# A change to a kernel

A Trainium2 kernel in raw Bass. Each change is traced through the code before it is run; then its result is given, and at the end why.

## The inputs

From the reference program:

~~~python
D_MODEL = 1024
BATCH = 1
SEQ = 512
DEPTH = 2
DEC_BATCH = 8
DEC_SEQ = 8
PAST_LEN = 4096
PAGE_SIZE = 128
D_MIX = D_MODEL
LRU_WIDTH = D_MIX // 4
LRU_BLOCKS = 4
LRU_BLOCK_W = LRU_WIDTH // LRU_BLOCKS
LRU_CONV_W = 4
LRU_C = 8.0
SC_WIDTH = D_MIX // 4
SC_CONV_W = 3
MLA_HEADS = 8
QK_NOPE = 64
QK_ROPE = 32
V_HEAD = (D_MIX - LRU_WIDTH - SC_WIDTH) // MLA_HEADS
Q_LORA = 256
KV_LORA = 128
ROPE_THETA = 10000.0
Q_BLOCK = 128
SM_SCALE = (QK_NOPE + QK_ROPE) ** -0.5
N_IN = 2 * LRU_WIDTH + 3 * SC_WIDTH + Q_LORA + KV_LORA + QK_ROPE
N_GROUPS = 4
EXPERTS_PER_GROUP = 4
N_EXPERTS = N_GROUPS * EXPERTS_PER_GROUP
TOP_K = 2
D_FF_EXPERT = D_MODEL // 4
ALPHA = (2 * DEPTH) ** 0.25
BETA = (8 * DEPTH) ** -0.25
LN_EPS = 1e-5
RMS_EPS = 1e-6
kernel_name = "hymba_rglru_sconv_mla_hmoe_step"
~~~

The reference program's inputs, by name, type and shape:

~~~text
x_prompt: float32 [1, 512, 1024]
x_sample: float32 [8, 8, 1024]
cache_ckv: float32 [2, 320, 128, 128]
cache_krope: float32 [2, 320, 128, 32]
state_lru_h: float32 [2, 8, 256]
state_lru_conv: float32 [2, 8, 3, 256]
state_sconv: float32 [2, 8, 2, 256]
page_table: int32 [8, 32]
w_in: float32 [2, 1024, 1696]
lru_conv_w: float32 [2, 4, 256]
lru_conv_b: float32 [2, 256]
lru_gate_x_w: float32 [2, 4, 64, 64]
lru_gate_x_b: float32 [2, 256]
lru_gate_a_w: float32 [2, 4, 64, 64]
lru_gate_a_b: float32 [2, 256]
lru_lambda: float32 [2, 256]
sc_conv_w: float32 [2, 3, 256]
q_norm_g: float32 [2, 256]
kv_norm_g: float32 [2, 128]
w_uq: float32 [2, 256, 768]
w_uk: float32 [2, 128, 8, 64]
w_uv: float32 [2, 128, 8, 64]
w_out: float32 [2, 1024, 1024]
ln_mix_g: float32 [2, 1024]
ln_mix_b: float32 [2, 1024]
router_group_w: float32 [2, 1024, 4]
router_group_b: float32 [2, 4]
router_expert_w: float32 [2, 1024, 16]
router_expert_b: float32 [2, 16]
w_gate: float32 [2, 16, 1024, 256]
w_up: float32 [2, 16, 1024, 256]
w_down: float32 [2, 16, 256, 1024]
ln_ffn_g: float32 [2, 1024]
ln_ffn_b: float32 [2, 1024]
~~~

## The kernel

This version passes the check below. Parts that the changes do not touch are left out, as marked.

~~~python
from contextlib import ExitStack
import numpy as np
import concourse.bass as bass
from concourse import mybir
F32 = mybir.dt.float32
I32 = mybir.dt.int32
ALU = mybir.AluOpType
ACT = mybir.ActivationFunctionType
AX = mybir.AxisListType.X
P = 128
D = 1024
DEPTH = 2
SEQ = 512
NB = 8
NS = 8
NTOK = SEQ + NB * NS
TILES = 5
HALF = NTOK // 2
KC = D // P
# ... lines 20 to 23 left out
PAST, PAGE = 4096, 128
# ... lines 25 to 28 left out
NE, FF = 16, 256
C = 128
SCALE = QK ** -0.5
ALPHA = (2 * DEPTH) ** 0.25
LN_EPS, RMS_EPS = 1e-5, 1e-6
MORE = (NTOK - 1) // C
ORDER = [0, 1, 2, 4, 3]
EARLY = 3
# ... lines 37 to 41 left out
LP = 604
# ... lines 43 to 50 stand in the diff
LOADS = [10, 9, 9, 9, 10, 10]
# ... lines 52 to 57 left out
def rows(t):
    return P if t < 4 else NTOK - SEQ
def cols(t):
    return slice(P * t, P * t + rows(t))
# ... lines 62 to 68 left out
class Own:
    def __init__(self, eng, sem, base=0):
        self.eng, self.sem, self.base, self.n = eng, sem, base, 0
    def __call__(self, ins):
        self.n += 1
        ins.then_inc(self.sem, 1)
    def settle(self):
        self.eng.wait_ge(self.sem, self.base + self.n)
    def link(self, ins):
        self(ins)
        self.settle()
def build(nc, a, o):
    ctx = ExitStack()
    with ctx:
# ... lines 83 to 94 stand in the diff
        scattered2 = ctx.enter_context(nc.semaphore("scattered2"))
        g_loaded = [ctx.enter_context(nc.semaphore(f"g_loaded{i}")) for i in range(4)]
        per_layer = {}
        def sem(name, signals):
            s = ctx.enter_context(nc.semaphore(name))
            per_layer[s.num] = signals
# ... lines 101 to 107 stand in the diff
        conv_ready, gate_made, gate_taken = sem("conv_ready", 2), sem("gate_made", 4), sem("gate_taken", 4)
# ... lines 109 to 121 left out
        idx_ready = sem("idx_ready", 1)
# ... lines 123 to 130 stand in the diff
        y_made, y_taken = sem("y_made", 5), sem("y_taken", 5)
# ... lines 132 to 141 stand in the diff
        ye_stored = [sem("ye_stored0", 16 * 8), sem("ye_stored1", 16 * 8)]
# ... lines 143 to 147 left out
        X = sb("X", [P, TILES, D])
# ... lines 149 to 154 left out
        KRT = sb("KRT", [ROPE, NTOK])
        wq_mem = sb("wq_mem", [P, 2 * D])
# ... lines 157 to 167 stand in the diff
        first_row = sb("first_row", [P, 1])
        idx_f = sb("idx_f", [P, NB * CHUNKS])
# ... lines 170 to 177 left out
        PS = ctx.enter_context(nc.psum_tensor("PS", [P, 8, 512], F32))
        xT = xt_mem[:, :].rearrange("p (c t) -> p c t", c=KC)
# ... lines 180 to 189 left out
        ln_rows = wq_mem[:, :].rearrange("p (a n) -> p a n", a=2)
        ident = const[:, C_ID:C_ID + P]
        tri = const[:, C_TRI:C_TRI + P]
        ones = const[:, C_ONE:C_ONE + P]
# ... lines 194 to 198 left out
        limits = const[:, C_LIM:C_LIM + MORE]
        pri = const[:, C_PRI:C_PRI + NE]
# ... lines 201 to 206 stand in the diff
            assert at[0] <= 17800, at[0]
            return arena[:, at[0] - n:at[0]]
        def v3(ap, k):
            return ap.rearrange("p (a b) -> p a b", a=k)
        PT = v3(take(TILES * 416), TILES)
# ... lines 212 to 244 left out
        xe_at = at[0]
        XE = v3(take(2 * D), 2)
        XET = take(2 * D).rearrange("p (b k n) -> p b k n", b=2, k=KC)
# ... lines 248 to 253 stand in the diff
        rt_at = [g_at]
# ... lines 255 to 260 left out
        GE, EL, EQ, POSF, DG = r5(4), r5(NE), r5(NE), r5(NE), r5(5)
        MM = r_take(3 * TILES * NE).rearrange("p (k t e) -> p k t e", k=3, t=TILES)
# ... lines 263 to 275 left out
        BN = sb("BN", [P, 2, 16])
        LSUM = sb("LSUM", [P, 4, NH])
        RL = sb("RL", [P, 4, NH])
        eps = sb("eps", [P, 3])
# ... lines 280 to 296 left out
        def lay(ap, l):
            sub = ap[bass.ds(l, 1)]
            names = "bcdef"[:len(ap.shape) - 1]
            return sub.rearrange(f"a {names[0]} {' '.join(names[1:])} -> (a {names[0]}) {' '.join(names[1:])}")
# ... lines 301 to 308 left out
        def load_params(eng, l):
            eng.dma_start(par[:, :, :], lay(a["par"], l)).then_inc(par_loaded, 16)
            eng.dma_start(gatew[:, :, :, :], lay(a["gatew"], l)).then_inc(par_loaded, 16)
            eng.dma_start(kvg[:, :], lay(a["kvg"], l).partition_broadcast(P)).then_inc(par_loaded, 16)
            eng.dma_start(w_ukT[:, :, :], lay(a["w_ukT"], l)).then_inc(par_loaded, 16)
# ... lines 314 to 326 stand in the diff
                sp.dma_start(slab(n % RING), lay(a["w_in"], l)[:, n, :]).then_inc(ring_loaded[n % RING], 16)
            for n in range(RING):
                w_in_load(0, n)
            for l in range(DEPTH):
                def w_out_load(n):
                    sp.dma_start(w_outs[n], lay(a["w_out"], l)[:, n, :]).then_inc((ring_loaded[5], wo_loaded, wo_loaded, ring_loaded[4])[n], 16)
# ... lines 333 to 341 left out
                sp.dma_start(slab(0), lay(a["w_in"], l)[:, 6, :]).then_inc(ring_loaded[0], 16)
                if l == 0:
                    sp.wait_ge(zero_ready, 1)
                    sp.dma_start(xs.rearrange("(p k) (j n) -> p (k j) n", p=P, n=256),
                                 zero[:, :].unsqueeze(1).to_broadcast([P, SLOTS // P * 4, 256])).then_inc(xs_zeroed, 16)
                    sp.dma_start(ys[NE * C:SLOTS, :].rearrange("(p k) (j n) -> p (k j) n", p=P, n=256),
                                 zero[:, :].unsqueeze(1).to_broadcast([P, OVER * C // P * 4, 256])).then_inc(xs_zeroed, 16)
                sp.wait_ge(norm_ready, count(l, norm_ready, TILES + 1))
                sp.dma_start(lay(o["ckv_p"], l).rearrange("b (t p) r -> p (b t) r", p=P), CKV[:, 0:4, :]).then_inc(out_stored, 16)
                sp.dma_start(lay(o["kr_p"], l).rearrange("b (t p) r -> p (b t) r", p=P), KR[:, 0:4, :]).then_inc(out_stored, 16)
                sp.dma_start(lay(o["ckv_s"], l).rearrange("b s r -> (b s) r"), CKV[0:64, 4, :]).then_inc(out_stored, 16)
                sp.dma_start(lay(o["kr_s"], l).rearrange("b s r -> (b s) r"), KR[0:64, 4, :]).then_inc(out_stored, 16)
# ... lines 354 to 359 left out
                    sp.dma_start(dst, ST2[at0:at0 + n, :]).then_inc(out_stored, 16)
# ... lines 361 to 366 stand in the diff
                for i in range(4):
# ... lines 368 to 376 left out
                sp.dma_start(ln_rows, lay(a["ln_mix"], l).partition_broadcast(P)).then_inc(ln_loaded, 16)
# ... lines 378 to 387 left out
                def xe_load(e, q):
                    sp.dma_start(XE[:, q, :], xs.rearrange("(e s) d -> e s d", s=C)[bass.ds(e, 1)].rearrange("e s d -> (e s) d")
                                 ).then_inc(xe_loaded[q], 16)
                def ye_store(e, q):
                    sp.wait_ge(ye_act, count(l, ye_act, e + 1))
                    sp.wait_ge(ye_dve, count(l, ye_dve, e + 1))
                    sp.sem_inc(held, 1)
                    sp.dma_start(ys.rearrange("(e s) d -> e s d", s=C)[bass.ds(e, 1)].rearrange("e s d -> (e s) d"),
                                 YE[:, q, :]).then_inc(ye_stored[q], 16)
                def moe_step(e, q, load_x=True, load_gu=True, load_dn=True):
                    if load_x:
                        sp.wait_ge(xet_made, count(l, xet_made, 2 * e + 2))
                        sp.sem_inc(held, 1)
                        xe_load(e + 2, q)
                    if load_gu:
                        sp.wait_ge(gu_made, count(l, gu_made, e + 1))
                        sp.sem_inc(held, 1)
                        for k in range(2):
                            expert_load(e + 2, 3 * q + k, k)
                    if load_dn:
                        sp.wait_ge(dn_made, count(l, dn_made, 2 * e))
                        sp.sem_inc(held, 1)
# ... lines 410 to 416 stand in the diff
# ... lines 417 to 424 left out
                sp.wait_ge(scattered2, l * (16 * 2 * EARLY) + 16 * 2 * EARLY)
                sp.sem_inc(held, 1)
# ... lines 427 to 522 left out
        def _(act):
            own = Own(act, act_own)
            for l in range(DEPTH):
# ... lines 526 to 555 left out
                act.activation(RST, SSQ, ACT.Sqrt, bias=eps[:, 0:1]).then_inc(rms_ready, 1)
# ... lines 557 to 559 left out
                def fm_copy(m):
                    act.wait_ge(fm_made, count(l, fm_made, m + 1))
                    j = m % 2
                    if m >= 6:
                        f = ACT.Gelu_apprx_tanh if m < 8 else ACT.Copy
                        act.activation(catT[:, m - 6, 0:HALF], PS[:, m % 2, 0:HALF], f)
                        act.activation(catT[:, m - 6, HALF:NTOK], PS[:, 2 + m % 2, 0:HALF], f).then_inc(fm_act, 1)
                    else:
                        act.activation(z_pad[:, j, 2:2 + HALF], PS[:, m % 2, 0:HALF], ACT.Copy)
                        act.activation(z_pad[:, j, 2 + HALF:2 + SEQ], PS[:, 2 + m % 2, 0:SEQ - HALF], ACT.Copy)
# ... lines 570 to 576 stand in the diff
# ... lines 577 to 674 left out
                for n in range(1, HALVES + 1):
                    for g in range(4):
                        ptd_copy(4 * (n - 1) + g)
                    if n == HALVES:
# ... lines 679 to 685 stand in the diff
                        o0_copy(n - 1)
                def norm(p):
                    r = rows(ORDER[p])
                    act.wait_ge(var_ready, count(l, var_ready, p + 1))
                    act.activation(BN[0:r, p % 2, 14:15], BN[0:r, p % 2, 13:14], ACT.Sqrt, bias=eps[0:r, 1:2]).then_inc(std_ready, 1)
                def x1_copy(p):
                    t = ORDER[p]
                    for half in range(2):
                        act.wait_ge(x1_made, count(l, x1_made, 2 * p + half + 1))
# ... lines 695 to 701 stand in the diff
                act.wait_ge(yc_made, count(l, yc_made, 1))
                act.activation(catT[0:64, 4:8, SEQ:NTOK], v3(PS[0:64, 5, 0:256], 4), ACT.Copy).then_inc(yc_act, 1)
# ... lines 704 to 707 left out
                x1_copy(2)
# ... lines 709 to 717 stand in the diff
                    act.wait_ge(xet_made, count(l, xet_made, 2 * e + 1))
                    act.activation(XET[:, q, 0:4, :], v3(PS[:, 0, :], 4), ACT.Copy).then_inc(xet_act, 1)
                def silu(e, q):
                    act.wait_ge(gu_made, count(l, gu_made, e + 1))
                    act.activation(SG[:, q, :], PS[:, 2 + q, 0:2 * C], ACT.Silu).then_inc(silu_ready, 1)
# ... lines 723 to 745 left out
                with act.If(n_over > 0):
                    with act.Fori(0, n_over) as i:
# ... lines 748 to 750 left out
                        act.activation(SG[:, 0, :], PS[:, 2, 0:2 * C], ACT.Silu).then_inc(ov_act[l], 1)
# ... lines 752 to 754 left out
            for t in range(TILES):
                act.wait_ge(var_ready, 2 * TILES * DEPTH - TILES + t + 1)
                act.activation(BN[0:rows(t), t % 2, 14:15], BN[0:rows(t), t % 2, 13:14], ACT.Sqrt, bias=eps[0:rows(t), 2:3]
# ... lines 758 to 775 stand in the diff
# ... lines 776 to 786 left out
                dve.sem_inc(ssq_ready, 1)
# ... lines 788 to 795 left out
# ... lines 796 to 802 stand in the diff
                    own(dve.tensor_scalar(PT[0:r, t, 0:QL], PT[0:r, t, 0:QL], RST[0:r, 2 * t:2 * t + 1], None, ALU.mult))
                    dve.scalar_tensor_tensor(out=CKV[0:r, t, :], in0=PT[0:r, t, QL:QL + R], scalar=RST[0:r, 2 * t + 1:2 * t + 2],
                                             in1=kvg[0:r, :], op0=ALU.mult, op1=ALU.mult).then_inc(norm_ready, 1)
                own.settle()
                dve.sem_inc(norm_ready, 1)
                dve.wait_ge(table_loaded, l * 16 + 16)
# ... lines 809 to 957 left out
                def max_d(n):
                    j, hf = n // 2, n % 2
# ... lines 960 to 966 stand in the diff
                    dve.wait_ge(dnm_ready, count(l, dnm_ready, 2 * j + 2))
                    dve.wait_ge(nmn_ready, count(l, nmn_ready, 1))
                    dve.tensor_reduce(NSD[:, j:j + 1], NM3[:, :, j], AX, ALU.min).then_inc(ns_ready, 1)
                def combine(j):
# ... lines 971 to 974 left out
                    own.link(dve.reciprocal(LD[:, j:j + 1], LD[:, j:j + 1]))
# ... lines 976 to 982 stand in the diff
# ... lines 983 to 1015 left out
                def stats(v, q):
                    bn = BN[0:v.shape[0], q, :]
# ... lines 1018 to 1020 left out
                def gain(n, v, t, q):
                    r = rows(t)
                    bn = BN[0:r, q, :]
# ... lines 1024 to 1026 left out
                    dve.scalar_tensor_tensor(out=X[0:r, t, :], in0=v, scalar=bn[:, 15:16], in1=ln_rows[0:r, 1, :], op0=ALU.mult, op1=ALU.add
                                             ).then_inc(x_ready, 1)
                def residual(p):
                    t = ORDER[p]
                    r = rows(t)
                    dve.wait_ge(y_made, count(l, y_made, p + 1))
                    if t == 4:
                        for q in range(2):
                            part = X[0:64, 4, 512 * q:512 * q + 512]
                            ins = dve.scalar_tensor_tensor(out=part, in0=part, scalar=ALPHA, in1=PS[64 * q:64 * q + 64, 2, :],
                                                           op0=ALU.mult, op1=ALU.add)
                    else:
                        b = 2 * (t % 2) if p < EARLY else 0
                        part = X[:, t, 256:D]
                        dve.wait_ge(y0_taken, count(l, y0_taken, 2))
                        ins = dve.scalar_tensor_tensor(out=part, in0=part, scalar=ALPHA, in1=PS[:, b:b + 2, :].rearrange("p a b -> p (a b)")[:, 256:D],
                                                       op0=ALU.mult, op1=ALU.add)
# ... lines 1044 to 1049 stand in the diff
                    residual(p)
                    t = ORDER[p]
                    gain(p + 1, X[0:rows(t), t, :], t, p % 2)
                norm_mix(0)
                norm_mix(1)
                dve.wait_ge(yc_made, count(l, yc_made, 1))
# ... lines 1056 to 1068 stand in the diff
                    own.link(dve.tensor_reduce(g_max, lg_g, AX, ALU.max))
                    own.link(dve.tensor_tensor(ge, lg_g, g_max.unsqueeze(2).to_broadcast([P, n, 4]), ALU.is_equal))
                    own.link(dve.tensor_tensor(ge, ge, each(pri[:, 0:4], n), ALU.mult))
                    own.link(dve.tensor_reduce(g_top, ge, AX, ALU.max))
                    own.link(dve.tensor_tensor(ge, ge, g_top.unsqueeze(2).to_broadcast([P, n, 4]), ALU.subtract))
                    own.link(dve.scalar_tensor_tensor(out=el.rearrange("p t (g e) -> p t g e", g=4), in0=ge.unsqueeze(3).to_broadcast([P, n, 4, 4]),
                                                      scalar=-NEG, in1=lg_e, op0=ALU.mult, op1=ALU.add))
                    for k, (m, top) in enumerate([(m1, t1), (m2, t2)]):
                        mm = MM[:, k, p0:p1, :]
                        own.link(dve.tensor_reduce(m, el, AX, ALU.max))
                        own.link(dve.tensor_tensor(eq, el, over16(m, n), ALU.is_equal))
                        own.link(dve.tensor_tensor(eq, eq, each(pri, n), ALU.mult))
                        own.link(dve.tensor_reduce(top, eq, AX, ALU.max))
                        own.link(dve.tensor_tensor(mm, eq, over16(top, n), ALU.is_equal))
                        if k == 0:
                            own.link(dve.scalar_tensor_tensor(out=el, in0=mm, scalar=NEG, in1=el, op0=ALU.mult, op1=ALU.add))
                    dve.tensor_tensor(MM[:, 2, p0:p1, :], MM[:, 0, p0:p1, :], MM[:, 1, p0:p1, :], ALU.add).then_inc(m_ready, 1)
                    own(dve.tensor_tensor(DG[:, p0:p1, 0:4], lg_g, g_max.unsqueeze(2).to_broadcast([P, n, 4]), ALU.subtract))
                    own(dve.tensor_tensor(DG[:, p0:p1, 4], m2, m1, ALU.subtract))
                def pick(dst, places, p0, p1):
                    n = p1 - p0
                    both = PICK[:, 0:2 * n * NE].rearrange("p (k t e) -> p k t e", k=2, t=n)
                    own.link(dve.tensor_tensor(both, MM[:, 0:2, p0:p1, :], places.unsqueeze(1).to_broadcast([P, 2, n, NE]), ALU.mult))
# ... lines 1092 to 1098 stand in the diff
                posf, eq = POSF[:, 0:EARLY, :], EQ[:, 0:EARLY, :]
                pos = v3(PS[:, 2, 0:EARLY * NE], EARLY)
                dve.wait_ge(pos_made, count(l, pos_made, 1))
                own(dve.tensor_tensor(posf, pos, each(first_slot, EARLY), ALU.add))
# ... lines 1103 to 1118 stand in the diff
                own.link(dve.scalar_tensor_tensor(out=OB, in0=INC[:, 0:NE], scalar=float(C), in1=gap, op0=ALU.mult, op1=ALU.add))
                own.link(dve.scalar_tensor_tensor(out=eq, in0=pos, scalar=float(C), in1=each(OB, n), op0=ALU.is_ge, op1=ALU.mult))
                own.link(dve.tensor_tensor(posf, posf, eq, ALU.add))
                pick(slot_i[:, :, EARLY:TILES], posf, EARLY, TILES).then_inc(slots_ready, 1)
                posf, eq = POSF[:, 0:EARLY, :], EQ[:, 0:EARLY, :]
# ... lines 1124 to 1200 left out
        def _(pe):
            pe.wait_ge(const_loaded, 16)
            pe.wait_ge(x_loaded, 32)
            for l in range(DEPTH):
                def turn_x(t):
                    r = rows(t)
                    if l > 0:
                        pe.wait_ge(x_ready, count(l, x_ready, t + 1 - TILES))
# ... lines 1209 to 1221 left out
                    narrow(t, slab(1), 256, 160).then_inc(tm_made, 1)
# ... lines 1223 to 1229 stand in the diff
                        for i in range(4):
                            ins = pe.transpose(PS[:, 4 + 2 * (p % 2) + half, P * i:P * i + r], X[0:r, t, 4 * half + i::KC], ident[0:r, 0:r])
                        ins.then_inc(x1_made, 1)
# ... lines 1233 to 1249 left out
                def project(m):
# ... lines 1251 to 1257 left out
                    for lo, n, bank in [(0, HALF, j), (HALF, HALF, 2 + j)]:
                        for c in range(KC):
                            ins = pe.matmul(PS[:, bank, 0:n], w[:, c, P * j:P * j + P], xT[:, c, lo:lo + n], start=(c == 0), stop=(c == KC - 1))
# ... lines 1261 to 1267 stand in the diff
                    for j in range(2):
# ... lines 1269 to 1277 left out
                for t in range(TILES):
# ... lines 1279 to 1284 left out
                    pe.transpose(PS[:, 6 + t % 2, 0:r], CKV[0:r, t, :], ident[0:r, 0:r])
# ... lines 1286 to 1292 stand in the diff
                for j in range(NH // 2):
# ... lines 1294 to 1413 left out
                def score_new():
                    pe.wait_ge(ot_taken, count(l, ot_taken, 4))
# ... lines 1416 to 1422 stand in the diff
                        pe.wait_ge(dpt_taken, count(l, dpt_taken, m - 1))
# ... lines 1424 to 1443 left out
                def turn_pn():
# ... lines 1445 to 1458 stand in the diff
# ... lines 1459 to 1497 left out
                def mix_out(p, quarters=range(1, 4)):
                    t = ORDER[p]
                    if p >= 2:
                        pe.wait_ge(y_taken, count(l, y_taken, p - 1))
# ... lines 1502 to 1516 left out
# ... lines 1517 to 1525 stand in the diff
                    for p in places_:
                        t = ORDER[p]
                        ins = pe.transpose(PS[0:rows(t), 3, 32 * p:32 * p + 20], LGT[:, cols(t)], ident[0:20, 0:20])
                    ins.then_inc(rt_made, 1)
                def places(p0, p1, at_):
# ... lines 1531 to 1533 left out
                    for p in range(p0, p1 - 1):
                        r, m = rows(ORDER[p]), p1 - 1 - p
# ... lines 1536 to 1541 stand in the diff
# ... lines 1542 to 1547 left out
# ... lines 1548 to 1553 stand in the diff
                mix_out(4, [2])
                pe.wait_ge(m_ready, count(l, m_ready, 1))
                pe.wait_ge(y_taken, count(l, y_taken, 4))
                places(0, EARLY, 0).then_inc(pos_made, 1)
                mix_out(4, [3])
# ... lines 1559 to 1567 stand in the diff
                          start=False, stop=True, skip_group_check=True)
                counts = PS[:, 2, 128:128 + NE]
# ... lines 1570 to 1576 stand in the diff
                            ins = pe.transpose(PS[:, half, P * i:P * i + C], src[:, 4 * half + i::KC], ident)
                        if ins_sem is xet_made or half == 1:
# ... lines 1579 to 1586 left out
                def down(q, slot, ins_sem):
                    for n in range(2):
# ... lines 1589 to 1591 left out
# ... lines 1592 to 1601 stand in the diff
                        pe.wait_ge(ring_loaded[3 * q + k], loaded(l, 3 * q + k, eload(3 * q + k, i)))
                    pe.wait_ge(xet_act, count(l, xet_act, e + 1))
                    pe.wait_ge(xet_dve, count(l, xet_dve, e + 1))
# ... lines 1605 to 1607 left out
                def d_step(e, q, i):
                    pe.wait_ge(ring_loaded[3 * q + 2], loaded(l, 3 * q + 2, eload(3 * q + 2, i)))
                    pe.wait_ge(h_ready, count(l, h_ready, e + 1))
                    if not isinstance(e, int) or e >= 2:
# ... lines 1612 to 1623 stand in the diff
# ... lines 1624 to 1650 left out
def _constants():
# ... lines 1652 to 1660 left out
    pos = np.concatenate([np.arange(SEQ), PAST + np.arange(NB * NS) % NS, np.zeros(64)]).astype(np.float32)
# ... lines 1662 to 1669 left out
    c[:, C_PRI:C_PRI + NE] = NE - e
# ... lines 1671 to 1676 stand in the diff
    from concourse.bass_utils import run_bass_kernel_spmd as _run
    g = {k: np.asarray(v) for k, v in inputs.items()}
    L = DEPTH
    arr = {"const": _constants(), "x_prompt": g["x_prompt"], "x_sample": g["x_sample"]}
# ... lines 1681 to 1689 left out
        arr[k] = g[k]
# ... lines 1691 to 1702 left out
    arr["par"] = np.concatenate(rows_, 1).reshape(L, NPAR, 2, P).transpose(0, 3, 2, 1)
# ... lines 1704 to 1710 stand in the diff
                                   g["cache_krope"].reshape(L * n_rows, KEYS_ROW, ROPE)], 2).reshape(L * n_rows, KROW)
# ... lines 1712 to 1723 left out
~~~

## The check

Each version is built for the chip and then run in the instruction-level simulator with its race detector on. The run must end, and the outputs must be finite and agree with the reference within bounds. A version can fail by a data race, a semaphore race, a deadlock, NaN or inf, wrong values, a read of memory that it has not written, or a refusal by the build. The simulator fills memory that was never written with NaN and refuses most reads of bytes that still belong to an earlier tile. The race detector takes semaphore waits and drains, with what follows from them, as order. Queue order serves between TensorE's matmuls and transposes, except in the row-tile case below; on another engine it does not order a compute instruction's write after an earlier compute instruction's read, whatever the distance. It also counts as data races, when nothing orders them, two engines on one PSUM bank and 32-partition quadrant, reads included; two matmuls from different row tiles of one tiling mode into one bank and quadrant; and two Pool instructions in which different Q7 cores both read or both write the same 16 partitions, the cores being counted from each operand's start partition. A wait on an engine's compute instruction covers its earlier compute instructions. Most reads of SBUF or PSUM bytes last written under another tensor's name are refused, padding included.

## Change 1, to the kernel above

~~~diff
--- before.py
+++ after.py
@@ -43,8 +43,8 @@
 P_CW, P_CB, P_GXB, P_GAB, P_LAM, P_SW, P_QG, P_H0, P_CS, P_SS = 0, 4, 5, 6, 7, 8, 11, 12, 20, 44
 NPAR = 60
 ST_H, ST_C, ST_S, NST = 0, 9, 36, 54
-C_ID, C_TRI, C_ONE, C_MASK, C_NEW, C_CS, C_SEL, C_P16, C_LIM, C_PRI, C_EC, C_GAP, C_IOTA, NCONST = np.cumsum(
-    [0, 128, 128, 128, 512, 256, 160, 8, 1, 4, 16, 16, 16, 16]).tolist()
+C_ID, C_TRI, C_ONE, C_MASK, C_NEW, C_CS, C_SEL, C_P16, C_LIM, C_PRI, C_EC, C_GAP, C_IOTA, C_ROW, NCONST = np.cumsum(
+    [0, 128, 128, 128, 512, 256, 160, 8, 1, 4, 16, 16, 16, 16, 128]).tolist()
 RING = 6
 SLAB = KC * W
 FIRST_E = 12
@@ -83,12 +83,11 @@
         def sb(name, shape, dt=F32):
             return ctx.enter_context(nc.sbuf_tensor(name, shape, dt))
         lasting = {}
-        for name in ["x_loaded", "table_loaded", "const_loaded", "xs_zeroed", "zero_ready", "dve_start",
-                     "dve_own", "act_own", "held"]:
+        for name in ["x_loaded", "table_loaded", "const_loaded", "xs_zeroed", "zero_ready", "dve_own", "act_own", "held"]:
             lasting[name] = ctx.enter_context(nc.semaphore(name))
         x_loaded, table_loaded, const_loaded = (lasting[n] for n in ["x_loaded", "table_loaded", "const_loaded"])
         xs_zeroed, zero_ready = (lasting[n] for n in ["xs_zeroed", "zero_ready"])
-        dve_start, dve_own, act_own, held = (lasting[n] for n in ["dve_start", "dve_own", "act_own", "held"])
+        dve_own, act_own, held = (lasting[n] for n in ["dve_own", "act_own", "held"])
         ring_loaded = [ctx.enter_context(nc.semaphore(f"ring_loaded{i}")) for i in range(RING)]
         kv_loaded = [ctx.enter_context(nc.semaphore(f"kv_loaded{i}")) for i in range(KVS)]
         scattered = ctx.enter_context(nc.semaphore("scattered"))
@@ -101,7 +100,7 @@
             return s
         def count(l, s, n):
             return l * per_layer[s.num] + n
-        par_loaded, uq_loaded, ln_loaded = sem("par_loaded", 16 * 7), sem("uq_loaded", 16 * 2), sem("ln_loaded", 16 * 2)
+        par_loaded, uq_loaded, ln_loaded = sem("par_loaded", 16 * 8), sem("uq_loaded", 16 * 2), sem("ln_loaded", 16 * 2)
         xt_made, xt_act = sem("xt_made", 10), sem("xt_act", 10)
         fm_made, fm_act, fm_dve = sem("fm_made", 10), sem("fm_act", 6), sem("fm_dve", 4)
         tm_made, tm_taken = sem("tm_made", 5), sem("tm_taken", 5)
@@ -123,8 +122,7 @@
         kt_ready, ds_made, dnm_ready, dp_ready = sem("kt_ready", 32), sem("ds_made", 8), sem("dnm_ready", 8), sem("dp_ready", 8)
         dpt_made, dpt_taken, dpv_made = sem("dpt_made", 32), sem("dpt_taken", 32), sem("dpv_made", 32)
         o0_taken, o1_taken, ns_ready, w3_ready = sem("o0_taken", 4), sem("o1_taken", 4), sem("ns_ready", 4), sem("w3_ready", 4)
-        sn_made, nmn_ready, pn_ready, ptn_made, ptn_taken, on_made = (
-            sem("sn_made", 1), sem("nmn_ready", 1), sem("pn_ready", 4), sem("ptn_made", 1), sem("ptn_taken", 1), sem("on_made", 1))
+        new_made, nmn_ready, pn_ready, ptn_taken = sem("new_made", 3), sem("nmn_ready", 1), sem("pn_ready", 4), sem("ptn_taken", 1)
         wo_loaded = sem("wo_loaded", 16 * 2)
         olt_made, olt_taken = sem("olt_made", 1), sem("olt_taken", 2)
         yc_made, yc_act, yc_dve = sem("yc_made", 1), sem("yc_act", 1), sem("yc_dve", 1)
@@ -132,10 +130,11 @@
         y0_made, y0_taken = sem("y0_made", 2), sem("y0_taken", 2)
         var_ready, std_ready, x_ready = sem("var_ready", 10), sem("std_ready", 10), sem("x_ready", 10)
         x1_made, x1_taken = sem("x1_made", 10), sem("x1_taken", 10)
-        lt_made, lt_taken = sem("lt_made", 2), sem("lt_taken", 2)
+        lt_made, lt_taken = sem("lt_made", 1), sem("lt_taken", 1)
+        wg_ready, wg_made, oh_ready = sem("wg_ready", 1), sem("wg_made", 1), sem("oh_ready", 2)
         rt_made, lg_ready, re_ready = sem("rt_made", 2), sem("lg_ready", 1), sem("re_ready", 1)
         m_ready, pos_made, early_ready, slots_ready = sem("m_ready", 2), sem("pos_made", 2), sem("early_ready", 1), sem("slots_ready", 2)
-        xe_loaded = [sem("xe_loaded0", 16 * 8), sem("xe_loaded1", 16 * 8)]
+        xe_loaded = [sem("xe_loaded0", 16 * 7), sem("xe_loaded1", 16 * 8)]
         xet_made, xet_act, xet_dve = sem("xet_made", 32), sem("xet_act", 16), sem("xet_dve", 16)
         gu_made, silu_ready, h_ready = sem("gu_made", 16), sem("silu_ready", 16), sem("h_ready", 16)
         dn_made, ye_act, ye_dve = sem("dn_made", 32), sem("ye_act", 16), sem("ye_dve", 16)
@@ -157,11 +156,12 @@
         gatew = sb("gatew", [P, 2, 2, P])
         w_ukT = sb("w_ukT", [NOPE, NH, R])
         w_uv = sb("w_uv", [P, NH * VH])
-        wr = sb("wr", [P, KC, 20])
+        wr = sb("wr", [P, KC, 22])
         par = sb("par", [P, 2, NPAR])
         kvg = sb("kvg", [P, R])
         rbias = sb("rbias", [20, 1])
-        const = sb("const", [P, NCONST])
+        rbias_row = sb("rbias_row", [P, 20])
+        const = sb("const", [P, C_ROW])
         zero = sb("zero", [P, 256])
         arena = sb("arena", [P, 17800])
         small = sb("small", [P, 64])
@@ -201,6 +201,7 @@
         first_slot = const[:, C_EC:C_EC + NE]
         gap = const[:, C_GAP:C_GAP + NE]
         iota = const[0:1, C_IOTA:C_IOTA + OVER]
+        slot_row = zero[:, 0:C]
         at = [0]
         def take(n):
             at[0] += n
@@ -248,6 +249,10 @@
         SG = v3(take(2 * 2 * C), 2)
         HT = take(2 * 2 * C).rearrange("p (b k n) -> p b k n", b=2, k=2)
         YE = v3(take(2 * D), 2)
+        OH = v3(arena[:, xe_at:xe_at + TILES * C], TILES)
+        WG = v3(arena[:, xe_at + 5 * D:xe_at + 5 * D + KC * 40], KC)
+        WGS = arena[:, xe_at + 5 * D + 320:xe_at + 5 * D + 360]
+        LG = v3(arena[:, xe_at + 5 * D + 360:xe_at + 5 * D + 400], 2)
         g_at = at[0]
         take(4 * D)
         G = [v3(arena[:, at_:at_ + 2 * D], 2) for at_ in (g_at, g_at + 2 * D, xe_at, xe_at + 2 * D)]
@@ -314,13 +319,14 @@
             eng.dma_start(w_uv[:, :], lay(a["w_uv"], l)).then_inc(par_loaded, 16)
             eng.dma_start(wr[:, :, :], lay(a["wr"], l)).then_inc(par_loaded, 16)
             eng.dma_start(rbias[:, :], lay(a["rbias"], l)).then_inc(par_loaded, 16)
+            eng.dma_start(rbias_row[:, :], lay(a["rbias"], l).rearrange("n a -> (a n)").partition_broadcast(P)).then_inc(par_loaded, 16)
         def load_queries(eng, l):
             eng.dma_start(w_uq, lay(a["w_uq"], l).rearrange("(k p) n -> p k n", p=P)).then_inc(uq_loaded, 16)
             eng.dma_start(w_uk, lay(a["w_uk"], l)).then_inc(uq_loaded, 16)
         block = ctx.enter_context(nc.Block())
         @block.sync
         def _(sp):
-            sp.dma_start(const[:, :], a["const"]).then_inc(const_loaded, 16)
+            sp.dma_start(const[:, :], a["const"][:, 0:C_ROW]).then_inc(const_loaded, 16)
             sp.dma_start(X[:, 0:4, :], a["x_prompt"].rearrange("a (t p) d -> p (a t) d", p=P)).then_inc(x_loaded, 16)
             sp.dma_start(X[0:64, 4, :], a["x_sample"].rearrange("b s d -> (b s) d")).then_inc(x_loaded, 16)
             def w_in_load(l, n):
@@ -361,6 +367,9 @@
                 sp.wait_ge(out_stored, count(l, out_stored, 16 * 10))
                 sp.sem_inc(states_stored, 1)
                 sp.wait_ge(fm_made, count(l, fm_made, 10))
+                if l == 0:
+                    sp.wait_ge(xs_zeroed, 32)
+                    sp.dma_start(slot_row, a["const"][:, C_ROW:C_ROW + C]).then_inc(const_loaded, 16)
                 w_out_load(0)
                 sp.wait_ge(idx_ready, count(l, idx_ready, 1))
                 sp.wait_ge(ql_taken, count(l, ql_taken, 1))
@@ -410,7 +419,6 @@
                         expert_load(e + 1, 3 * (1 - q) + 2, 2)
                     ye_store(e - 1, 1 - q)
                 sp.wait_ge(scattered, l * (16 * 2 * TILES) + 16 * 2 * TILES)
-                xe_load(0, 0)
                 xe_load(1, 1)
                 sp.wait_ge(xet_made, count(l, xet_made, 2))
                 xe_load(2, 0)
@@ -570,7 +578,7 @@
                         act.activation(seg_z(z_pad, j, 2, NS), v3(PS[:, 2 + m % 2, SEQ - HALF:HALF], NB), ACT.Copy).then_inc(fm_act, 1)
                 for m in range(2, 4):
                     fm_copy(m)
-                act.wait_ge(par_loaded, count(l, par_loaded, 16 * 7))
+                act.wait_ge(par_loaded, count(l, par_loaded, 16 * 8))
                 for g in range(2):
                     for j in range(2):
                         n = 2 * g + j
@@ -679,7 +687,7 @@
                         break
                     exp_d(n)
                     if n == 1:
-                        act.wait_ge(ptn_made, count(l, ptn_made, 1))
+                        act.wait_ge(new_made, count(l, new_made, 2))
                         act.activation(PTN, PS[0:64, 7, :], ACT.Copy).then_inc(ptn_taken, 1)
                     if n % 2 == 1:
                         weights(n // 2)
@@ -695,7 +703,7 @@
                         act.activation(xT[:, 4 * half:4 * half + 4, cols(t)], v3(PS[:, 4 + 2 * (p % 2) + half, :], 4)[:, :, 0:rows(t)], ACT.Copy
                                        ).then_inc(x1_taken, 1)
                 def lt_copy(n, lo, hi):
-                    act.wait_ge(par_loaded, count(l, par_loaded, 16 * 7))
+                    act.wait_ge(par_loaded, count(l, par_loaded, 16 * 8))
                     act.wait_ge(lt_made, count(l, lt_made, n + 1))
                     act.activation(LGT[:, lo:hi], PS[0:20, 6, 0:hi - lo], ACT.Identity, bias=rbias[:, 0:1]).then_inc(lt_taken, 1)
                 norm(0)
@@ -709,9 +717,8 @@
                 lt_copy(0, 0, EARLY * P)
                 norm(3)
                 x1_copy(3)
+                x1_copy(4)
                 norm(4)
-                x1_copy(4)
-                lt_copy(1, EARLY * P, NTOK)
                 act.wait_ge(lg_ready, count(l, lg_ready, 1))
                 act.activation(DG, DG, ACT.Exp).then_inc(re_ready, 1)
                 def xet_copy(e, q):
@@ -758,18 +765,18 @@
                                ).then_inc(std_ready, 1)
         @block.vector
         def _(dve):
-            dve.memset(PT[64:P, 4, :], 0.0).then_inc(dve_start, 1)
-            dve.memset(eps[:, 0:1], RMS_EPS).then_inc(dve_start, 1)
-            dve.memset(eps[:, 1:2], LN_EPS).then_inc(dve_start, 1)
-            dve.memset(eps[:, 2:3], LN_EPS / ALPHA ** 2).then_inc(dve_start, 1)
-            dve.memset(small[:, :], 1.0).then_inc(dve_start, 1)
-            dve.memset(first_row[:, :], 0.0).then_inc(dve_start, 1)
-            dve.wait_ge(dve_start, 6)
+            own = Own(dve, dve_own)
+            own(dve.memset(PT[64:P, 4, :], 0.0))
+            own(dve.memset(eps[:, 0:1], RMS_EPS))
+            own(dve.memset(eps[:, 1:2], LN_EPS))
+            own(dve.memset(eps[:, 2:3], LN_EPS / ALPHA ** 2))
+            own(dve.memset(small[:, :], 1.0))
+            own(dve.memset(first_row[:, :], 0.0))
+            own.settle()
             dve.wait_ge(const_loaded, 16)
             layer_rows = float(a["cache"].shape[0] // DEPTH)
-            own = Own(dve, dve_own)
             for l in range(DEPTH):
-                dve.wait_ge(par_loaded, count(l, par_loaded, 16 * 7))
+                dve.wait_ge(par_loaded, count(l, par_loaded, 16 * 8))
                 own(dve.memset(xa_pad[:, :, 0:3], 0.0))
                 own(dve.memset(z_pad[:, :, 0:2], 0.0))
                 for j in range(2):
@@ -796,7 +803,7 @@
                 own(dve.tensor_tensor(KR[:, :, 0:16], r4[0], r4[1], ALU.subtract))
                 own.link(dve.tensor_tensor(KR[:, :, 16:32], r4[2], r4[3], ALU.add))
                 dve.wait_ge(rms_ready, count(l, rms_ready, 1))
-                dve.wait_ge(par_loaded, count(l, par_loaded, 16 * 7))
+                dve.wait_ge(par_loaded, count(l, par_loaded, 16 * 8))
                 own.link(dve.reciprocal(RST, RST))
                 for t in range(TILES):
                     r = rows(t)
@@ -960,7 +967,7 @@
                     dve.wait_ge(ds_made, count(l, ds_made, n + 1))
                     dve.tensor_reduce(NM3[:, hf, j:j + 1], PS[:, 0:4, :], mybir.AxisListType.XY, ALU.max, negate=True).then_inc(dnm_ready, 1)
                 def max_new():
-                    dve.wait_ge(sn_made, count(l, sn_made, 1))
+                    dve.wait_ge(new_made, count(l, new_made, 1))
                     own.link(dve.tensor_tensor(PN[:, :], PS[:, 7, 0:PAIRS * 64], mask_new, ALU.add))
                     dve.tensor_reduce(NM3[:, 2, :], v3(PN[:, :], PAIRS), AX, ALU.max, negate=True).then_inc(nmn_ready, 1)
                 def smallest(j):
@@ -976,7 +983,7 @@
                     own.link(dve.tensor_scalar(w, w, LD[:, j:j + 1], None, ALU.mult))
                     dve.wait_ge(o0_taken, count(l, o0_taken, j + 1))
                     own.link(dve.tensor_scalar(ol, O0, W3[:, 0, j:j + 1], None, ALU.mult))
-                    dve.wait_ge(on_made, count(l, on_made, 1))
+                    dve.wait_ge(new_made, count(l, new_made, 3))
                     own.link(dve.scalar_tensor_tensor(out=ol, in0=PS[:, 7, R * j:R * j + R], scalar=W3[:, 2, j:j + 1], in1=ol,
                                                       op0=ALU.mult, op1=ALU.add))
                     dve.wait_ge(dpv_made, count(l, dpv_made, 4 * (2 * j + 2)))
@@ -1044,6 +1051,10 @@
                     ins.then_inc(y_taken, 1)
                     dve.wait_ge(y_taken, count(l, y_taken, p + 1))
                     stats(X[0:r, t, :], p % 2)
+                for k in range(2):
+                    own(dve.tensor_tensor(WG[:, :, 20 * k:20 * k + 20], wr[:, :, 0:20], wr[:, :, 20 + k:21 + k].to_broadcast([P, KC, 20]), ALU.mult))
+                own.settle()
+                dve.sem_inc(wg_ready, 1)
                 dve.wait_ge(ln_loaded, count(l, ln_loaded, 16))
                 own(dve.memset(OT[:, 0:1], 0.0))
                 def norm_mix(p):
@@ -1056,13 +1067,15 @@
                 dve.tensor_copy(catT[64:P, 4:8, SEQ:NTOK], v3(PS[0:64, 6, 0:256], 4)).then_inc(yc_dve, 1)
                 norm_mix(2)
                 norm_mix(3)
+                dve.wait_ge(wg_made, count(l, wg_made, 1))
+                own(dve.tensor_copy(WGS[:, 0:20], PS[:, 7, 0:20]))
+                own(dve.tensor_tensor(WGS[:, 20:40], PS[:, 7, 20:40], rbias_row[:, :], ALU.add))
                 def over16(ap, n):
                     return ap.unsqueeze(2).to_broadcast([P, n, NE])
                 def each(ap, n):
                     return ap.unsqueeze(1).to_broadcast([P, n, ap.shape[1]])
-                def route(p0, p1):
+                def route(p0, p1, lg):
                     n = p1 - p0
-                    lg = v3(PS[:, 3, 32 * p0:32 * p1], n)
                     lg_g, lg_e = lg[:, :, 0:4], lg[:, :, 4:20].rearrange("p t (g e) -> p t g e", g=4)
                     ge, el, eq = GE[:, p0:p1, :], EL[:, p0:p1, :], EQ[:, p0:p1, :]
                     g_max, g_top, m1, t1, m2, t2 = (SC[:, k, p0:p1] for k in range(6))
@@ -1092,7 +1105,7 @@
                     own.link(dve.tensor_reduce(SL[:, :, p0:p1], both, AX, ALU.add))
                     return dve.tensor_copy(dst, SL[:, :, p0:p1])
                 dve.wait_ge(rt_made, count(l, rt_made, 1))
-                route(0, EARLY)
+                route(0, EARLY, v3(PS[:, 3, 0:32 * EARLY], EARLY))
                 dve.wait_ge(m_ready, count(l, m_ready, 1))
                 own.link(dve.tensor_tensor(CUM, MM[:, 2, 0, :], MM[:, 2, 1, :], ALU.add))
                 own(dve.tensor_tensor(CUM, CUM, MM[:, 2, 2, :], ALU.add))
@@ -1103,16 +1116,37 @@
                 own.link(dve.tensor_scalar(GEA, pos, float(C), None, ALU.is_ge))
                 own.link(dve.scalar_tensor_tensor(out=eq, in0=GEA, scalar=1e6, in1=posf, op0=ALU.mult, op1=ALU.add))
                 pick(slot_a[:, :, :], eq, 0, EARLY).then_inc(early_ready, 1)
-                norm_mix(4)
+                dve.wait_ge(const_loaded, 32)
+                def one_hot(p):
+                    return dve.tensor_scalar(OH[:, p, :], slot_row, POSF[:, p, 0:1], MM[:, 2, p, 0:1], ALU.is_equal, ALU.mult)
+                own(one_hot(0))
+                own(one_hot(1))
+                own(one_hot(2))
+                own.settle()
+                dve.sem_inc(oh_ready, 1)
+                residual(4)
+                raw, bn = X[:, 3, :], BN[:, 0, :]
+                dve.wait_ge(std_ready, count(l, std_ready, TILES))
+                own.link(dve.reciprocal(bn[:, 15:16], bn[:, 14:15]))
+                own.link(dve.tensor_scalar(bn[:, 0:1], bn[:, 12:13], bn[:, 15:16], -1.0, ALU.mult, ALU.mult))
+                own(dve.scalar_tensor_tensor(out=LG[:, 1, :], in0=WGS[:, 0:20], scalar=bn[:, 0:1], in1=WGS[:, 20:40], op0=ALU.mult, op1=ALU.add))
+                dve.wait_ge(x1_made, count(l, x1_made, 10))
+                own(dve.scalar_tensor_tensor(out=raw, in0=raw, scalar=bn[:, 12:13], in1=ln_rows[:, 0, :], op0=ALU.subtract, op1=ALU.mult))
                 dve.wait_ge(rt_made, count(l, rt_made, 2))
-                route(EARLY, TILES)
+                own(dve.tensor_tensor(LG[:, 0, :], PS[:, 3, 96:116], rbias_row[:, :], ALU.add))
+                own.link(dve.scalar_tensor_tensor(out=LG[:, 1, :], in0=PS[:, 3, 128:148], scalar=bn[:, 15:16], in1=LG[:, 1, :], op0=ALU.mult, op1=ALU.add))
+                route(EARLY, TILES, LG)
+                dve.scalar_tensor_tensor(out=raw, in0=raw, scalar=bn[:, 15:16], in1=ln_rows[:, 1, :], op0=ALU.mult, op1=ALU.add
+                                         ).then_inc(x_ready, 1)
                 own.settle()
                 dve.sem_inc(lg_ready, 1)
                 n = TILES - EARLY
                 posf, eq = POSF[:, EARLY:TILES, :], EQ[:, EARLY:TILES, :]
                 pos = v3(PS[:, 2, 64:64 + n * NE], n)
                 dve.wait_ge(pos_made, count(l, pos_made, 2))
-                own(dve.tensor_tensor(posf, pos, each(first_slot, n), ALU.add))
+                own.link(dve.tensor_tensor(posf, pos, each(first_slot, n), ALU.add))
+                own(one_hot(3))
+                one_hot(4).then_inc(oh_ready, 1)
                 own.link(dve.tensor_tensor(OTC, PS[:, 2, 128:128 + NE].unsqueeze(2).to_broadcast([P, NE, MORE]), each(limits, NE), ALU.is_gt))
                 own.link(dve.tensor_reduce(OT[:, 1:NE + 1], OTC, AX, ALU.add))
                 own.link(dve.tensor_tensor_scan(INC, ones[:, 0:NE + 1], OT, 0.0, ALU.mult, ALU.add))
@@ -1223,7 +1257,10 @@
                 def turn_x1(p):
                     t = ORDER[p]
                     r = rows(t)
-                    pe.wait_ge(x_ready, count(l, x_ready, p + 1))
+                    if p < TILES - 1:
+                        pe.wait_ge(x_ready, count(l, x_ready, p + 1))
+                    else:
+                        pe.wait_ge(y_taken, count(l, y_taken, TILES))
                     if p >= 2:
                         pe.wait_ge(x1_taken, count(l, x1_taken, 2 * p - 2))
                     for half in range(2):
@@ -1261,7 +1298,7 @@
                     ins.then_inc(fm_made, 1)
                 for m in range(4):
                     project(m)
-                pe.wait_ge(par_loaded, count(l, par_loaded, 16 * 7))
+                pe.wait_ge(par_loaded, count(l, par_loaded, 16 * 8))
                 pe.wait_ge(conv_ready, count(l, conv_ready, 2))
                 pe.wait_ge(tm_taken, count(l, tm_taken, TILES))
                 for g in range(2):
@@ -1286,7 +1323,7 @@
                     pe.transpose(PS[0:ROPE, 6 + t % 2, P:P + r], KR[0:r, t, :], ident[0:r, 0:r]).then_inc(kt_made, 1)
                 for m in range(6, 8):
                     project(m)
-                pe.wait_ge(par_loaded, count(l, par_loaded, 16 * 7))
+                pe.wait_ge(par_loaded, count(l, par_loaded, 16 * 8))
                 pe.wait_ge(uq_loaded, count(l, uq_loaded, 16 * 2))
                 pe.wait_ge(ckt_ready, count(l, ckt_ready, TILES))
                 pe.wait_ge(cqt_ready, count(l, cqt_ready, TILES))
@@ -1416,7 +1453,7 @@
                     for j in range(PAIRS):
                         pe.matmul(PS[:, 7, 64 * j:64 * j + 64], QLd[:, P * j:P * j + P], CKT[:, SEQ:NTOK], start=True, stop=False)
                         ins = pe.matmul(PS[:, 7, 64 * j:64 * j + 64], QRr[0:ROPE, P * j:P * j + P], KRT[:, SEQ:NTOK], start=False, stop=True)
-                    ins.then_inc(sn_made, 1)
+                    ins.then_inc(new_made, 1)
                 def turn_pd(m):
                     pe.wait_ge(dp_ready, count(l, dp_ready, m // 4 + 1))
                     if m >= 2:
@@ -1445,14 +1482,14 @@
                     pe.wait_ge(pn_ready, count(l, pn_ready, PAIRS))
                     for j in range(PAIRS):
                         ins = pe.transpose(PS[0:64, 7, P * j:P * j + P], PN[:, 64 * j:64 * j + 64], ident)
-                    ins.then_inc(ptn_made, 1)
+                    ins.then_inc(new_made, 1)
                 def weigh_new():
                     pe.wait_ge(ptn_taken, count(l, ptn_taken, 1))
                     for j in range(PAIRS):
                         for c in range(2):
                             ins = pe.matmul(PS[64 * c:64 * c + 64, 7, R * j:R * j + R], PTN[:, P * j + 64 * c:P * j + 64 * c + 64], CKV[0:64, 4, :],
                                             start=True, stop=True)
-                    ins.then_inc(on_made, 1)
+                    ins.then_inc(new_made, 1)
                 pe.wait_ge(qr_ready, count(l, qr_ready, 1))
                 pe.wait_ge(ql_taken, count(l, ql_taken, 1))
                 pe.wait_ge(q4_loaded, count(l, q4_loaded, 16 * 19))
@@ -1517,9 +1554,9 @@
                     if n == 3:
                         ins.then_inc(y_made, 1)
                 def logits(n, lo, hi):
-                    pe.wait_ge(par_loaded, count(l, par_loaded, 16 * 7))
+                    pe.wait_ge(par_loaded, count(l, par_loaded, 16 * 8))
                     for c in range(KC):
-                        ins = pe.matmul(PS[0:20, 6, 0:hi - lo], wr[:, c, :], xT[:, c, lo:hi], start=(c == 0), stop=(c == KC - 1))
+                        ins = pe.matmul(PS[0:20, 6, 0:hi - lo], wr[:, c, 0:20], xT[:, c, lo:hi], start=(c == 0), stop=(c == KC - 1))
                     ins.then_inc(lt_made, 1)
                 def turn_l(n, places_):
                     pe.wait_ge(lt_taken, count(l, lt_taken, n + 1))
@@ -1536,6 +1573,23 @@
                         ins = pe.matmul(v3(out[:, (p + 1 - p0) * NE:], m), ones[0:r, :], MM[0:r, 2, p, :].unsqueeze(1).to_broadcast([r, m, NE]),
                                         start=False, stop=True, skip_group_check=True)
                     return ins
+                def weigh_gains():
+                    pe.wait_ge(wg_ready, count(l, wg_ready, 1))
+                    for c in range(KC):
+                        ins = pe.matmul(PS[:, 7, 0:40], ones, WG[:, c, :], start=(c == 0), stop=(c == KC - 1))
+                    ins.then_inc(wg_made, 1)
+                def late_logits(p):
+                    t = ORDER[p]
+                    pe.wait_ge(x1_taken, count(l, x1_taken, 2 * p + 2))
+                    for c in range(KC):
+                        ins = pe.matmul(PS[0:rows(t), 3, 32 * p:32 * p + 20], xT[:, c, cols(t)], wr[:, c, 0:20], start=(c == 0), stop=(c == KC - 1))
+                    if p == TILES - 1:
+                        ins.then_inc(rt_made, 1)
+                def dispatch(half, i, p, start, stop):
+                    t = ORDER[p]
+                    r = rows(t)
+                    return pe.matmul(PS[:, half, P * i:P * i + C], X[0:r, t, 4 * half + i::KC], OH[0:r, p, :], start=start, stop=stop,
+                                     skip_group_check=True)
                 mix_out(0)
                 turn_ol()
                 mix_out(1)
@@ -1548,6 +1602,7 @@
                 mix_out(3)
                 turn_x1(2)
                 pe.wait_ge(x1_taken, count(l, x1_taken, 2 * EARLY))
+                weigh_gains()
                 logits(0, 0, EARLY * P)
                 mix_out(4, [1])
                 turn_l(0, range(EARLY))
@@ -1559,9 +1614,13 @@
                 turn_x1(3)
                 turn_x1(4)
                 pe.wait_ge(early_ready, count(l, early_ready, 1))
-                pe.wait_ge(x1_taken, count(l, x1_taken, 10))
-                logits(1, EARLY * P, NTOK)
-                turn_l(1, range(EARLY, TILES))
+                late_logits(3)
+                late_logits(4)
+                pe.wait_ge(oh_ready, count(l, oh_ready, 1))
+                for half in range(2):
+                    for i in range(4):
+                        for p in range(EARLY):
+                            dispatch(half, i, p, p == 0, p == EARLY - 1)
                 pe.wait_ge(m_ready, count(l, m_ready, 2))
                 places(EARLY, TILES, 64)
                 pe.matmul(PS[:, 2, 64:64 + 2 * NE].rearrange("p (t e) -> p t e", t=2), ones, CUM.unsqueeze(1).to_broadcast([P, 2, NE]),
@@ -1570,7 +1629,14 @@
                 pe.matmul(counts, ones, CUM, start=True, stop=False)
                 pe.matmul(counts, ones[0:64, :], MM[0:64, 2, 3, :], start=False, stop=False)
                 pe.matmul(counts, ones, MM[:, 2, 4, :], start=False, stop=True).then_inc(pos_made, 1)
-                pe.wait_ge(slots_ready, count(l, slots_ready, 2))
+                pe.wait_ge(oh_ready, count(l, oh_ready, 2))
+                pe.wait_ge(x_ready, count(l, x_ready, TILES))
+                for half in range(2):
+                    for i in range(4):
+                        dispatch(half, i, 3, False, False)
+                        ins = dispatch(half, i, 4, False, True)
+                    ins.then_inc(xet_made, 1)
+                pe.wait_ge(slots_ready, count(l, slots_ready, 1))
                 def turn_e(src, ins_sem):
                     for half in range(2):
                         for i in range(4):
@@ -1592,10 +1658,9 @@
                         if ins_sem is dn_made or n == 1:
                             ins.then_inc(ins_sem, 1)
                 def t_step(e, q, i):
-                    pe.wait_ge(xe_loaded[q], count(l, xe_loaded[q], i * 16 + 16))
-                    if not isinstance(e, int) or e > 0:
-                        pe.wait_ge(xet_act, count(l, xet_act, e))
-                        pe.wait_ge(xet_dve, count(l, xet_dve, e))
+                    pe.wait_ge(xe_loaded[q], count(l, xe_loaded[q], i * 16 + 16 * q))
+                    pe.wait_ge(xet_act, count(l, xet_act, e))
+                    pe.wait_ge(xet_dve, count(l, xet_dve, e))
                     turn_e(XE[:, q, :], xet_made)
                 def g_step(e, q, i):
                     for k in range(2):
@@ -1612,12 +1677,12 @@
                         pe.wait_ge(ye_act, count(l, ye_act, e - 1))
                         pe.wait_ge(ye_dve, count(l, ye_dve, e - 1))
                     down(q, 3 * q + 2, dn_made)
-                t_step(0, 0, 0)
                 g_step(0, 0, 0)
+                pe.wait_ge(slots_ready, count(l, slots_ready, 2))
+                d_step(0, 0, 0)
                 t_step(1, 1, 0)
                 g_step(1, 1, 0)
                 t_step(2, 0, 1)
-                d_step(0, 0, 0)
                 g_step(2, 0, 1)
                 t_step(3, 1, 1)
                 d_step(1, 1, 0)
@@ -1671,6 +1736,7 @@
     c[:, C_EC:C_EC + NE] = e * C
     c[:, C_GAP:C_GAP + NE] = (NE - 1) * C - e * C
     c[:, C_IOTA:C_IOTA + NE] = e
+    c[:, C_ROW:C_ROW + C] = np.arange(C)
     return c
 def kernel(**inputs):
     import concourse.bacc as _bacc
@@ -1704,7 +1770,8 @@
     arr["kvg"] = g["kv_norm_g"][:, None]
     arr["ln_mix"] = np.stack([g["ln_mix_g"], g["ln_mix_b"]], 1)
     arr["ln_ffn"] = np.stack([g["ln_ffn_g"], g["ln_ffn_b"]], 1)
-    arr["wr"] = np.concatenate([g["router_group_w"], g["router_expert_w"]], 2).reshape(L, P, KC, 20)
+    arr["wr"] = np.concatenate([g["router_group_w"], g["router_expert_w"], g["ln_mix_g"][:, :, None], g["ln_mix_b"][:, :, None]],
+                               2).reshape(L, P, KC, 22)
     arr["rbias"] = np.concatenate([g["router_group_b"], g["router_expert_b"]], 1)[:, :, None]
     n_rows = g["cache_ckv"].shape[1] * ROWS_PAGE
     arr["cache"] = np.concatenate([g["cache_ckv"].reshape(L * n_rows, KEYS_ROW, R),
~~~

### Trace

1. The hunks, in order.
- Constants: C_ROW and 128 columns are added. `const` holds C_ROW columns; the row is loaded later into `slot_row = zero[:, 0:C]`.
- Semaphores: `dve_start` is replaced by `dve_own`. `par_loaded` becomes 8 loads, `new_made` (3) replaces three semaphores, `lt_*` drop to 1, `wg_ready`, `wg_made` and `oh_ready` (2) are new, and `xe_loaded0` becomes 16*7.
- Buffers: `wr` gets 22 columns and `rbias_row` is new. OH lies over XE; WG, WGS and LG lie at xe_at+5D.
- SP: the `rbias_row` load (in layer 0 ACT issues it), the slot-row load and the removal of `xe_load(0, 0)`.
- ACT: `x1_copy(4)` moves before `norm(4)`, and the second `lt_copy` goes.
- DVE: WG products, WGS, one-hot rows, and the last tile's norm split around routing.
- PE: raw transpose for p=4, `weigh_gains` (bank 7), `late_logits` (bank 3), `dispatch` (banks 0, 1), and the new expert-0 start.
- Host: `wr` gains g and b columns; the row is `np.arange(C)`.

2. Slot row. SP waits `xs_zeroed` 32 before overwriting `zero`, so both zero-fill DMAs have finished reading it. Can the second increment of `const_loaded` meet somebody's wait for 16? SP has first passed `fm_made` 10, and PE made those only after `const_loaded` 16, so the first load is complete. DVE waits 32 before `one_hot`. Closed.

3. `new_made`. PE alone increments it, in the order scores, transposes, weights, and the waits are 1, 2, 3 in that order. ACT's PTN wait of 2 and combine's wait of 3 match. `dve_own` starts with six memsets followed by `own.settle()`. Both close.

4. Arena places. XE takes 2D, XET 2D, SG 512, HT 512, so xe_at+5D is the start of YE[0]. WG (320), WGS (40) and LG (40) fill 400 of its 1024 columns. OH is 5*128 = 640 columns, inside XE[0]. `xe_load(2, 0)` waits `xet_made` 2, which follows every dispatch read of OH. YE[0] is first written after `dn_made`, behind PE's `slots_ready` 2, which follows DVE's last LG read. What lay there earlier in the layer is partly in lines left out.

5. XE counts. q=0 loads are e=2,4,..,14, seven. `t_step(2, 0, 1)` waits 1*16+0 = 16; `t_step(1, 1, 0)` waits 16; `t_step(3, 1, 1)` waits 32; e=14 with i=7 waits 112. They agree with 16*7 and 16*8. Expert 0's `xet_made` comes twice, once per half.

6. Bank 7. `weigh_gains` writes columns 0..39 after `x1_taken` 6, so turn_x1(1)'s data are out. Does `turn_x1(3)`, which writes bank 7, overtake DVE's WGS reads? `x_ready` 4 is incremented before them. But PE has passed `m_ready` 1 first, a DVE instruction issued after the WGS copies. Closed by `pe.wait_ge(m_ready, count(l, m_ready, 1))`.

7. Banks 0 and 1. Dispatch could overwrite mix_out(4), since `oh_ready` 1 is raised before `residual(4)`. `turn_x1(4)`, ahead on PE, waits `y_taken` 5, which residual(4) raises after its read. Closed.

8. Bank 2. `g_step(0, 0, 0)` writes bank 2, where DVE reads `pos` and the counts, before PE waits `slots_ready` 2. It waits `xet_dve` 1. In the earlier version `xet_made` came only after `slots_ready` 2, so DVE's unchanged XET copies must stand after that increment. The wait covers the reads.

9. Bank 3. `late_logits` waits on `early_ready`, after the first routing's reads. The last `late_logits` gives `rt_made` 2. Rows 64..127 of columns 96..115 are stale, and those tokens do not exist; `DG` and routing there were equally stale before.

10. Raw tile. PE transposes X[:, 3, :] after `y_taken` 5, and DVE overwrites it only after `x1_made` 10. ACT's `x1_copy(4)` and then `norm(4)` need only residual(4), so no cycle forms.

11. LG[:, 1, :]. It is written by an `own(...)` and then read by the `own.link` that adds PS[:, 3, 128:148]. Between them stand two other DVE instructions and the waits `x1_made` 10 and `rt_made` 2, neither of which follows from that write. No settle covers this read-after-write. The Trainium skill's VectorE page measured stale reads between consecutive instructions and says one intervening DVE op removes them; here two intervene. The values should be right. Whether the detector counts this pair is the open part, since the check's statement about distance is made for a write after a read.

12. The algebra of the last tile. LN(x)·w = rstd*(Σ raw·g·w) − mean*rstd*Σ g·w + Σ b·w + bias. WGS supplies the last three terms. `late_logits(4)` multiplies raw xT by `wr[:, c, 0:20]`, without g, and `x1_copy` is a plain Copy. Does g enter anywhere else on this path? WG is used only by `weigh_gains`. Tile 3's logits are right only if `ln_mix_g` is all ones, and the input values are not printed.

13. Dispatch accumulation. First phase, half 0: `dispatch(half, i, p, p == 0, p == EARLY - 1)` for i=0..3, each writing columns 128*i..128*i+127 of bank 0.
- i=0: p=0 starts, p=1 and 2 add. Bits are set on columns 0..127.
- i=1: p=0 has start=True. The Trainium skill's PSUM page says such a matmul clears the written bits of the whole 2 KiB bank over the quadrants written, not the data. Columns 0..127 keep the sum but lose their bits.
- i=2 clears those of i=1, and i=3 those of i=2. At the end only columns 384..511 have bits set. Bank 1 goes the same way.

14. Second phase: `dispatch(half, i, 3, False, False)`, then p=4 with start False. Does p=3 add to the early sum? For i=0, 1, 2 the bits are clear, so p=3 overwrites columns 0..383 and sets the bits, and p=4 adds to that. For i=3 the bits are set and both add. Nothing between the phases writes bits in banks 0 or 1: places and counts use bank 2. `skip_group_check=True` means that no group check raises an objection.

15. Consequence. In expert 0's XET, six of eight feature chunks lose what tiles p=0, 1 and 2 put there. Every token among the first 384 routed to expert 0 has zeros in those chunks, because its one-hot column is zero in tiles p=3 and p=4. The overwriting matmul writes finite values, so no NaN follows. Those tokens get a wrong expert output in both layers, and X, caches and states of layer 1 inherit it.

16. Weighing. The wrong expert-0 input (steps 13 to 15) is certain on every schedule and independent of the gains. The missing g in step 12 adds to it if the gains are not one. The unsettled LG read in step 11 could be reported earlier as a data race, but two instructions separate the pair. No wait examined is unsatisfiable. The forecast is a run that ends with finite outputs that disagree with the reference.

Verdict before the run: it gives wrong values (chance of passing: 3 in 100).

### Result

The version failed with a data race.

~~~text
RaceCondition: Single-core race (core 0)
READ(arena) without proper synchronization with prior op WRITE(arena) which is DVE instruction #423, but this READ is only synchronized with DVE instructions through #422.
Prior Instruction I-2947 : DVE TensorScalarPtr wait:S[dve_own]>=192 out=[dt.float32@arena_set+7548:[[17800, 128], [1, 20]]] in=[dt.float32@arena_set+7488:[[17800, 128], [1, 20]], dt.float32@BN_set:[[32, 128], [1, 1]], dt.float32@arena_set+7508:[[17800, 128], [1, 20]]] op0=AluOpType.mult reverse0=False op1=AluOpType.add reverse1=False apply_transpose=False is_tensor_scalar_addr=False is_scalar_tensor_tensor=True is_tensor_tensor_scan=False negate_second_output=False  update:S[dve_own]++1
Current Instruction I-2952 : DVE TensorScalarPtr out=[dt.float32@arena_set+7548:[[17800, 128], [1, 20]]] in=[dt.float32@PS_set+1664:[[4096, 128], [1, 20]], dt.float32@BN_set+15:[[32, 128], [1, 1]], dt.float32@arena_set+7548:[[17800, 128], [1, 20]]] op0=AluOpType.mult reverse0=False op1=AluOpType.add reverse1=False apply_transpose=False is_tensor_scalar_addr=False is_scalar_tensor_tensor=True is_tensor_tensor_scan=False negate_second_output=False  update:S[dve_own]++1
~~~

## Trying a fix

Step 11 found it: I-2947 (DVE #423) writes `LG[:, 1, :]` at arena+7548, and I-2952 reads it, synchronized only through #422. A link on the `LG[:, 0, :]` add supplies the missing settle. Steps 12 to 14 hold too: `late_logits` needs `WG`, and each bank needs one start.

~~~diff
--- before.py
+++ after.py
@@ -1134,5 +1134,5 @@
                 own(dve.scalar_tensor_tensor(out=raw, in0=raw, scalar=bn[:, 12:13], in1=ln_rows[:, 0, :], op0=ALU.subtract, op1=ALU.mult))
                 dve.wait_ge(rt_made, count(l, rt_made, 2))
-                own(dve.tensor_tensor(LG[:, 0, :], PS[:, 3, 96:116], rbias_row[:, :], ALU.add))
+                own.link(dve.tensor_tensor(LG[:, 0, :], PS[:, 3, 96:116], rbias_row[:, :], ALU.add))
                 own.link(dve.scalar_tensor_tensor(out=LG[:, 1, :], in0=PS[:, 3, 128:148], scalar=bn[:, 15:16], in1=LG[:, 1, :], op0=ALU.mult, op1=ALU.add))
                 route(EARLY, TILES, LG)
@@ -1581,7 +1581,8 @@
                 def late_logits(p):
                     t = ORDER[p]
+                    w = WG if p == TILES - 1 else wr
                     pe.wait_ge(x1_taken, count(l, x1_taken, 2 * p + 2))
                     for c in range(KC):
-                        ins = pe.matmul(PS[0:rows(t), 3, 32 * p:32 * p + 20], xT[:, c, cols(t)], wr[:, c, 0:20], start=(c == 0), stop=(c == KC - 1))
+                        ins = pe.matmul(PS[0:rows(t), 3, 32 * p:32 * p + 20], xT[:, c, cols(t)], w[:, c, 0:20], start=(c == 0), stop=(c == KC - 1))
                     if p == TILES - 1:
                         ins.then_inc(rt_made, 1)
@@ -1621,5 +1622,5 @@
                     for i in range(4):
                         for p in range(EARLY):
-                            dispatch(half, i, p, p == 0, p == EARLY - 1)
+                            dispatch(half, i, p, i == 0 and p == 0, p == EARLY - 1)
                 pe.wait_ge(m_ready, count(l, m_ready, 2))
                 places(EARLY, TILES, 64)
~~~

The link settles every earlier counted DVE write, `LG[:, 1, :]` included, and adds no count to another semaphore. One start per bank clears all its bits; the other chunks then overwrite once and accumulate, so the early sums survive. `WG` keeps its arena place until `YE` is written behind `slots_ready` 2. The remaining risk is a later race in left-out lines, such as arena reuse or the parameter reload, which the first report hid. Chance of passing: 82 in 100.

The patched version passed the check.

The pass confirms that the three hunks together satisfy the check; it was not run on a chip. Only the race is tied to a message: no run tested the `WG` hunk or the `i == 0 and p == 0` hunk alone, and `WG` matters only if `ln_mix_g` is not all ones. The link cures the race and keeps the whole change.

## Why change 1 failed

The deciding rule is the check's: off TensorE, order comes from waits and drains, with what follows from them, not from queue distance. `own` only increments `dve_own`; `settle` waits. Before the change there was no `LG`: `route` read the late logits from PSUM, behind `rt_made` 2. On a chip, the Trainium skill's VectorE page measured stale same-engine reads only between consecutive instructions and found one intervening operation enough. Two stand here, so this pair is likely an objection of the checker only (not run).

The trace in hindsight. Step 11 reached the pair and wrote "No settle covers this read-after-write", then left the detector open because its sentence on distance speaks of a write after a read. The sentence that names what counts as order lists waits and drains. An intervening instruction is neither, so the printed `own(...)` lines already gave a certain report.

Step 16 then ranked wrong values first and used "two instructions separate the pair" against the race. The detector stops the run at the read, before any output is compared, so a certain race comes ahead of wrong values.

Steps 13 and 14 hold by the code and the PSUM page's rule on `first_mm`, and step 12 holds with its condition on the gains. The patched version changes those lines too, but the failing run did not reach a comparison, so what they would have done to the outputs is not shown.

To carry over. When a new chain of VectorE instructions mixes `own` and `own.link`, check for each read that a settle, a drain or another wait that covers the write stands between the write and the read; other instructions, or waits that do not follow from the write, do not count as order for this detector.
